# A change to a kernel

A Trainium2 kernel in raw Bass. Each change is traced through the code before it is run; then its result is given, and at the end why.

## The inputs

From the reference program:

~~~python
D_MODEL = 1024
BATCH = 1
SEQ = 256
DEPTH = 2
DEC_BATCH = 8
DEC_SEQ = 1
PAST_LEN = 2048
PAGE_SIZE = 128
GDN_HEAD_DIM = 128
GDN_HEADS = D_MODEL // GDN_HEAD_DIM
GDN_DK = GDN_HEAD_DIM
GDN_DV = GDN_HEAD_DIM
GDN_CONV = 4
GDN_CHUNK = 64
GDN_QK_W = GDN_HEADS * GDN_DK
GDN_V_W = GDN_HEADS * GDN_DV
GDN_CONV_CH = 2 * GDN_QK_W + GDN_V_W
GDN_IN_COLS = GDN_CONV_CH + GDN_V_W + 2 * GDN_HEADS
SC_WIDTH = 3
D_FF = ((8 * D_MODEL // 3) + 255) // 256 * 256
N_EXPERTS = 8
TOP_K = 2
D_FF_EXPERT = 7 * D_MODEL // 2
N_EVEN_LAYERS = (DEPTH + 1) // 2
N_ODD_LAYERS = DEPTH // 2
ALPHA = (2.0 * DEPTH) ** 0.25
BETA_INIT = (8.0 * DEPTH) ** -0.25
LN_EPS = 1e-5
NORM_EPS = 1e-6
kernel_name = 'hybrid_gdn_shortconv_moe_step'
_drawn_inputs = setup_inputs
def setup_inputs(seed: int = 0) -> dict:
    key = jax.random.key(seed)
    ks = jax.random.split(key, 24)
    nrm = lambda k, shape, s: jax.random.normal(k, shape, jnp.float32) * s
    dt = jnp.exp(jax.random.uniform(ks[9], (N_EVEN_LAYERS, GDN_HEADS), jnp.float32,
                                    minval=math.log(1e-3), maxval=math.log(1e-1)))
    return {
        'x_prompt': nrm(ks[0], (BATCH, SEQ, D_MODEL), 1.0),
        'x_sample': nrm(ks[1], (DEC_BATCH, DEC_SEQ, D_MODEL), 1.0),
        'state_gdn_S': nrm(ks[2], (N_EVEN_LAYERS, DEC_BATCH, GDN_HEADS, GDN_DK, GDN_DV), 0.1),
        'state_gdn_conv': nrm(ks[3], (N_EVEN_LAYERS, DEC_BATCH, GDN_CONV - 1, GDN_CONV_CH), 1.0),
        'state_sconv': nrm(ks[4], (N_ODD_LAYERS, DEC_BATCH, SC_WIDTH - 1, D_MODEL), 1.0),
        'ln_g': 1.0 + nrm(ks[5], (DEPTH, 2, D_MODEL), 0.02),
        'ln_b': nrm(ks[6], (DEPTH, 2, D_MODEL), 0.02),
        'gdn_w_in': nrm(ks[7], (N_EVEN_LAYERS, D_MODEL, GDN_IN_COLS), D_MODEL ** -0.5),
        'gdn_conv_w': nrm(ks[8], (N_EVEN_LAYERS, GDN_CONV, GDN_CONV_CH), GDN_CONV ** -0.5),
        'gdn_a_log': jnp.log(jax.random.uniform(ks[10], (N_EVEN_LAYERS, GDN_HEADS), jnp.float32,
                                                minval=1.0, maxval=16.0)),
        'gdn_dt_bias': dt + jnp.log(-jnp.expm1(-dt)),
        'gdn_norm_w': 1.0 + nrm(ks[11], (N_EVEN_LAYERS, GDN_DV), 0.02),
        'gdn_w_out': nrm(ks[12], (N_EVEN_LAYERS, GDN_V_W, D_MODEL), GDN_V_W ** -0.5 * BETA_INIT),
        'sc_w_in': nrm(ks[13], (N_ODD_LAYERS, D_MODEL, 3 * D_MODEL), D_MODEL ** -0.5),
        'sc_conv_w': nrm(ks[14], (N_ODD_LAYERS, SC_WIDTH, D_MODEL), SC_WIDTH ** -0.5),
        'sc_w_out': nrm(ks[15], (N_ODD_LAYERS, D_MODEL, D_MODEL), D_MODEL ** -0.5 * BETA_INIT),
        'ffn_w_gu': nrm(ks[16], (N_EVEN_LAYERS, D_MODEL, 2 * D_FF), D_MODEL ** -0.5),
        'ffn_w_down': nrm(ks[17], (N_EVEN_LAYERS, D_FF, D_MODEL), D_FF ** -0.5 * BETA_INIT),
        'moe_w_router': nrm(ks[18], (N_ODD_LAYERS, D_MODEL, N_EXPERTS), D_MODEL ** -0.5),
        'moe_w_gu': nrm(ks[19], (N_ODD_LAYERS, N_EXPERTS, D_MODEL, 2 * D_FF_EXPERT), D_MODEL ** -0.5),
        'moe_w_down': nrm(ks[20], (N_ODD_LAYERS, N_EXPERTS, D_FF_EXPERT, D_MODEL),
                          D_FF_EXPERT ** -0.5 * BETA_INIT),
    }
def setup_inputs(seed=0):
    import zlib
    import numpy as np
    out = dict(_drawn_inputs(seed))
    spreads = {}
    factors = {'gdn_norm_w': 7.139}
    for name, (base, spread) in spreads.items():
        noise = np.random.default_rng([zlib.crc32(name.encode()), seed]).standard_normal(out[name].shape)
        drawn = base * np.exp(spread * noise) if base else spread * noise
        out[name] = __import__('jax').numpy.asarray(drawn.astype(out[name].dtype))
    for name, factor in factors.items():
        out[name] = (out[name] * factor).astype(out[name].dtype)
    return out
~~~

## The kernel

This version passes the check below. Parts that the changes do not touch are left out, as marked.

~~~python
import concourse.bass as bass
from concourse import mybir
from contextlib import ExitStack
import math
D = 1024
KT = D // 128
NP, NS = 256, 8
N = NP + NS
WIDE = N + 2
HEADS = 8
CH = 128
NCH = NP // CH
# ... lines 13 to 15 left out
QT = QKV // 128
SCW = 3
FF = 2816
FT = FF // 128
EX = 8
# ... lines 21 to 24 left out
RAW, SPLIT = 7, 3
# ... lines 26 to 32 left out
DOWN0 = GU0 + 2 * FF // 256
SCI0 = DOWN0 + FF // 256
SCO0 = SCI0 + 3 * D // 256
# ... lines 36 to 38 left out
    def __init__(self, engine, semaphore, base=0):
        self.engine, self.semaphore, self.base, self.count = engine, semaphore, base, 0
# ... lines 41 to 46 left out
def hybrid_step(nc, x_prompt, x_sample, state_gdn_S, state_gdn_conv, state_sconv, ln_g, ln_b, gdn_w_in,
# ... lines 48 to 54 left out
    with ExitStack() as ctx:
# ... lines 56 to 66 left out
        def sem(name):
            return ctx.enter_context(nc.semaphore(name))
# ... lines 69 to 72 left out
        ones = place("ones", [128, 128])
# ... lines 74 to 76 left out
        vecs = place("vecs", [128, KT, 27])
# ... lines 78 to 88 left out
        utail = place("utail", [128, QT, 11])
# ... lines 90 to 104 left out
        S = place("S", [128, HEADS, 128])
# ... lines 106 to 142 left out
        hh = place("hh", [128, FT, N], F32R, at=region)
        hl = place("hl", [128, FT, N], F32R, at=region + 4 * FT * N)
        sg = place("sg", [128, 4, WIDE], at=region + 8 * FT * N)
        hf = place("hf", [128, 4, WIDE], at=region + 8 * FT * N + 16 * WIDE)
# ... lines 147 to 150 left out
        su = place("su", [128, KT, SCW - 1 + N], at=region)
        sc = place("sc", [128, KT, N], at=region + 9 * D)
# ... lines 153 to 155 left out
        yh = place("yh", [128, KT, N], F32R, at=region + 28 * D)
        yl = place("yl", [128, KT, N], F32R, at=region + 37 * D)
# ... lines 158 to 176 left out
        before = place("before", [128, EX, EX], at=tab_at + 2016)
# ... lines 178 to 193 left out
        gbw = place("gbw", [128, KT, 2, EX], at=tab_at + 3200)
# ... lines 195 to 210 left out
        bank = [ctx.enter_context(nc.psum_tensor(f"bank{i}", [128, 512], F32)) for i in range(8)]
# ... lines 212 to 214 left out
        high_ready, low_ready, slot_used = sem("high_ready"), sem("low_ready"), sem("slot_used")
# ... lines 216 to 222 left out
        const_ready, mask_ready, pool_step = sem("const_ready"), sem("mask_ready"), sem("pool_step")
        dve_step, act_step = sem("dve_step"), sem("act_step")
        xT_psum, xh_ready, xl_ready = sem("xT_psum"), sem("xh_ready"), sem("xl_ready")
        nat_T, taps_ready, ab_psum = sem("nat_T"), sem("taps_ready"), sem("ab_psum")
        proj_out, conv_done, silu_done, tail_psum, tail_sb, tail_out = (
            sem("proj_out"), sem("conv_done"), sem("silu_done"), sem("tail_psum"), sem("tail_sb"), sem("tail_out"))
# ... lines 229 to 237 left out
            sem("d_ready"), sem("e_ready"), sem("eg_ready"), sem("qs_ready"), sem("kk_psum"),
            sem("at_ready"), sem("qkp_psum"), sem("qkm_ready"), sem("tt0_ready"))
        nat_psum, nat_ready, p1_psum, p1_ready, dd_psum, t_ready = (
            sem("nat_psum"), sem("nat_ready"), sem("p1_psum"), sem("p1_ready"), sem("dd_psum"), sem("t_ready"))
        vn_psum, vn_ready, s_psum, s_ready, ks_psum, r_ready, o_psum = (
# ... lines 243 to 249 stand in the diff
            sem("var_root"), sem("scaled"), sem("x_new"))
        gate_silu, h_ready, hh_ready, hl_ready = sem("gate_silu"), sem("h_ready"), sem("hh_ready"), sem("hl_ready")
        c_copied, u_ready, sy_ready, yh_ready, yl_ready = (
            sem("c_copied"), sem("u_ready"), sem("sy_ready"), sem("yh_ready"), sem("yl_ready"))
        stail_psum, stail_sb, stail_out = sem("stail_psum"), sem("stail_sb"), sem("stail_out")
        sgb_psum, nmr_ready, onehot_ready, xf_ready = (
            sem("sgb_psum"), sem("nmr_ready"), sem("onehot_ready"), sem("xf_ready"))
# ... lines 257 to 273 left out
        for i in range(FF // 256):
            dense += [cols(ffn_w_gu[0], 256 * i), cols(ffn_w_gu[0], FF + 256 * i)]
        dense += [ffn_w_down[0, 256 * i:256 * i + 256, :].rearrange("(k p) f -> p k f", p=128) for i in range(FF // 256)]
# ... lines 277 to 280 left out
        assert len(dense) == MOE0 and MOE0 % SPLIT == 0 and EXPERT_SLOTS % RAW == 0 and EXPERT_SLOTS % SPLIT == 0
# ... lines 282 to 285 left out
        def load(eng, n, src, before=0):
            r = n % RAW
            dst = raw[:, r, :].rearrange("p (k f) -> p k f", k=src.shape[1])
            if not isinstance(before, int) or n >= RAW:
                eng.wait_ge(slot_used, before + (n - RAW + 1))
            eng.dma_start(dst, src).then_inc(raw_in[r], 16)
        def split_high(eng, n, before=0, rounds=0):
            eng.wait_ge(raw_in[n % RAW], rounds + 16 * (n // RAW + 1))
            if n >= SPLIT:
                eng.wait_ge(slot_used, before + (n - SPLIT + 1))
            eng.activation(high[:, n % SPLIT, :], raw[:, n % RAW, :], ACT.Copy).then_inc(high_ready, 1)
        def split_low(eng, n, before=0):
            eng.wait_ge(high_ready, before + (n + 1))
            eng.tensor_tensor(low[:, n % RAW, :], raw[:, n % RAW, :], high[:, n % SPLIT, :].bitcast(F32),
                              ALU.subtract).then_inc(low_ready, 1)
        def first_slot(pe, n, b, l):
            wh = high[:, n % SPLIT, :].rearrange("p (k f) -> p k f", k=KT)
# ... lines 303 to 316 left out
            last.then_inc(slot_used, 1)
        def dense_slot(pe, n, b, act_h, act_l, arrive=None, between=None, half=None):
            wh = high[:, n % SPLIT, :].rearrange("p (k f) -> p k f", k=KT)
            wl = low[:, n % RAW, :].rearrange("p (k f) -> p k f", k=KT)
            pe.wait_ge(high_ready, n + 1)
            for t in range(2):
                f = slice(128 * t, 128 * t + 128)
                out = bank[b + t][:, 0:act_h.shape[2]]
                for k in range(KT):
                    if arrive is not None and t == 0:
                        arrive(k)
                    pe.matmul(out, wh[:, k, f], act_h[:, k, :], start=k == 0, stop=False)
                    pe.matmul(out, wh[:, k, f], act_l[:, k, :], start=False, stop=False)
                    if between is not None and k % 3 != 2:
                        between(t, k - k // 3)
                if t == 0:
                    pe.wait_ge(low_ready, n + 1)
                elif half is not None:
                    half()
                for k in range(KT):
                    if between is not None and k in (3, 6):
# ... lines 338 to 343 stand in the diff
            return 4 + tt if h == 0 else (0, 1, 7)[tt]
        def dec_bank(b):
            return (1, 0, 3, 2)[b % 4]
        def order(s, c, g):
            return 4 * (s - 1) + 2 * c + g + 1
# ... lines 349 to 416 left out
        def _(pool):
            step = Steps(pool, pool_step)
            pool.memset(ident[:, :], 0.0).then_inc(pool_step, 1)
            pool.memset(ones[:, :], 1.0).then_inc(const_ready, 1)
            pool.memset(eps[:, 0:1], NORM_EPS).then_inc(const_ready, 1)
            pool.memset(eps[:, 1:2], LN_EPS).then_inc(const_ready, 1)
            step.count = 1
            step.wait()
            pool.affine_select(out=ident[:, :], in_=ident[:, :], compare_op=ALU.not_equal, fill=1.0, base=0,
                               pattern=[[-1, 128]], channel_multiplier=1).then_inc(const_ready, 1)
            pool.memset(wabh[:, :, :].bitcast(F32), 0.0)
            pool.memset(wabl[:, :, :].bitcast(F32), 0.0).then_inc(const_ready, 1)
# ... lines 429 to 456 left out
            pool.dma_start(sconv_sample[0, :, 0:SCW - 2, :], state_sconv[0, :, 1:SCW - 1, :]).then_inc(hist_out, 16)
# ... lines 458 to 494 left out
            pool.wait_ge(tail_sb, 6)
# ... lines 496 to 504 left out
            pool.memset(su[:, :, 0:SCW - 1], 0.0).then_inc(const_ready, 1)
# ... lines 506 to 515 left out
            ins.then_inc(const_ready, 1)
            pool.wait_ge(stail_sb, 2)
            pool.dma_start(sconv_prompt[0, 0, :, :], stail_nat[0:2, :]).then_inc(stail_out, 16)
            pool.dma_start(sconv_sample[0, :, SCW - 2, :], stail_nat[2:10, :]).then_inc(stail_out, 16)
            pool.wait_ge(yl_ready, 8)
# ... lines 521 to 536 left out
            pool.tensor_copy(ebase[:, :], ebase_i[:, :]).then_inc(const_ready, 1)
            pool.wait_ge(slot_used, MOE0)
# ... lines 539 to 576 left out
        def _(act):
            step = Steps(act, act_step)
            for k in range(KT):
                act.wait_ge(xT_psum, k + 1)
                act.activation(xh[:, k, :], bank[k][:, 0:N], ACT.Copy).then_inc(xh_ready, 1)
                if k == 3:
                    split_high(act, 0)
            act.wait_ge(const_ready, 5)
            act.wait_ge(nat_in, 80)
            act.activation(wabh[:, :, 0:8], wab[:, :, 0:8], ACT.Copy)
            act.activation(wabh[:, :, 32:40], wab[:, :, 8:16], ACT.Copy).then_inc(wab_ready, 1)
# ... lines 588 to 590 left out
            for i in range(2):
                act.activation(taps[:, 12 * i:12 * i + 12, :],
                               bank[4 + i][:, 0:336].rearrange("p (t c) -> p t c", c=28), ACT.Copy).then_inc(taps_ready, 1)
            act.wait_ge(taps_ready, 2)
            for n in range(OUT0):
                act.wait_ge(slot_used, n + 1)
                for t in range(2):
                    f = 2 * n + t
                    src = bank[2 * (n % 2) + t][:, 0:N]
                    if f < QT:
                        act.activation(qkv[:, f, 0:NP], src[:, 0:NP], ACT.Copy, scale=taps[:, f, 27:28]).then_inc(proj_out, 1)
                    else:
                        act.activation(zgate[:, f - QT, :], src, ACT.Copy).then_inc(proj_out, 1)
# ... lines 604 to 635 left out
                if n in (3, 5, 7, 9):
# ... lines 637 to 647 left out
                    act.activation(squares[:, :, :], squares[:, :, :], ACT.Exp, scale=-0.5).then_inc(sq_inv, 1)
# ... lines 649 to 652 left out
                    if n == 9:
                        act.wait_ge(sq_log, 9)
                        act.activation(ssq[:, :, :], ssq[:, :, :], ACT.Exp, scale=-0.5).then_inc(sq_inv, 1)
# ... lines 656 to 675 left out
            act.activation(zgate[:, :, :], zgate[:, :, :], ACT.Copy, scale=norm_w[:, 0:1]).then_inc(z_ready, 1)
            act.wait_ge(delta_ready, 1)
            act.activation(osqs[:, :, :], qkv[:, 16:24, NP:N], ACT.Square).then_inc(osq_ready, 1)
            for i in range(4):
                c, g = i // 2, i % 2
                act.wait_ge(nat_psum, 4 + i + 1)
                for h in range(4):
                    ins = act.activation(Vn[:, c, 4 * g + h, :], heads(4 * c + 2 + g)[:, h, :], ACT.Copy,
                                         scale=gcol[:, c, 1, 4 * g + h:4 * g + h + 1])
                ins.then_inc(nat_ready, 1)
            act.wait_ge(qs_ready, 1)
            for i in range(4):
                c, g = i // 2, i % 2
                act.wait_ge(nat_psum, 8 + i + 1)
                for h in range(4):
                    ins = act.activation(Kn[:, c, 4 * g + h, :], heads(4 * c + 2 + g)[:, h, :], ACT.Copy,
                                         scale=kd[:, c, 4 * g + h:4 * g + h + 1])
# ... lines 693 to 695 left out
            act.activation(deltaT[:, :], bank[2][0:HEADS * NS, 128:256], ACT.Copy).then_inc(nat_ready, 1)
            act.activation(osqs[:, :, :], bank[2][:, 0:64].rearrange("p (h b) -> p h b", h=8), ACT.Ln, scale=1.0 / 128,
                           bias=eps[:, 0:1]).then_inc(osq_log, 1)
            act.wait_ge(osq_log, 1)
            act.activation(osqs[:, :, :], osqs[:, :, :], ACT.Exp, scale=-0.5).then_inc(osq_inv, 1)
            def values(c):
                for g in range(2):
                    act.wait_ge(vn_psum, 2 * c + g + 1)
                    act.activation(P1[:, c, 4 * g:4 * g + 4, :], heads(g), ACT.Copy).then_inc(vn_ready, 1)
# ... lines 705 to 708 left out
            def out_inverse(c):
                for g in range(2):
                    act.wait_ge(osq_psum, 2 * c + g + 2)
                    act.activation(T[:, c, 4 * g:4 * g + 4, :], heads(6 + g), ACT.Ln, scale=1.0 / 128,
                                   bias=eps[:, 0:1]).then_inc(osq_log, 1)
                for g in range(2):
                    act.wait_ge(osq_log, 2 * c + g + 2)
                    act.activation(T[:, c, 4 * g:4 * g + 4, :], T[:, c, 4 * g:4 * g + 4, :], ACT.Exp, scale=-0.5).then_inc(osq_inv, 1)
            def out_high(i, hs, cs):
                act.wait_ge(on_ready, i)
                act.activation(xh[:, hs, cs], qkv[:, 16 + hs.start:16 + hs.stop, cs], ACT.Copy).then_inc(xh_ready, 1)
# ... lines 720 to 731 left out
            for n in range(OUT0, GU0):
                act.wait_ge(slot_used, n + 1)
                split_high(act, n + SPLIT)
            def norm_halves(l):
                act.activation(xhb[:, :, N:WIDE], vecs[:, :, 4 + l:5 + l].to_broadcast([128, KT, 2]), ACT.Copy).then_inc(xh_ready, 1)
                for k in range(KT):
                    act.wait_ge(xc_ready, 8 * l + k + 1)
                    act.activation(xh[:, k, :], xres[:, k, :], ACT.Copy, scale=vecs[:, k, l:l + 1]).then_inc(xh_ready, 1)
                for k in range(KT):
                    act.activation(lnsq[:, k, :], xres[:, k, :], ACT.Square).then_inc(lnsq_ready, 1)
            def norm_scale(l):
                act.preload_act_table_set("natural_log")
                act.wait_ge(var_psum, l + 1)
                act.activation(rvar[:, :], bank[5][:, 0:N], ACT.Ln, scale=1.0 / D, bias=eps[:, 1:2]).then_inc(var_inv, 1)
                act.wait_ge(var_inv, l + 1)
                act.activation(rstd[:, 0:N], rvar[:, :], ACT.Exp, scale=-0.5).then_inc(var_root, 1)
            def norm_shift(l, k):
                act.wait_ge(scaled, 8 * l + k + 1)
                act.activation(xres[:, k, :], xres[:, k, :], ACT.Identity, bias=vecs[:, k, 4 + l:5 + l]).then_inc(x_new, 1)
            def tail_rows(i):
# ... lines 752 to 776 stand in the diff
                if 1 <= i <= HEADS:
                    h = i - 1
                    act.wait_ge(sf_in[h % 2], 32 * (h // 2 + 1))
                    for b in range(NS):
                        ins = act.activation(dB[:, h % 2, b, :], dB[:, h % 2, b, :], ACT.Copy, scale=kS[:, h, b:b + 1])
                    ins.then_inc(outer_ready, 1)
            for n in range(DOWN0, SCI0):
                act.wait_ge(slot_used, n + 1)
                split_high(act, n + SPLIT)
            norm_halves(1)
# ... lines 787 to 814 stand in the diff
            act.wait_ge(log_ready, 1)
            act.activation(rstd_n[:, :], rstd_n[:, :], ACT.Exp, scale=-0.5).then_inc(rstd_ready, 1)
            act.wait_ge(nmr_ready, 1)
            act.wait_ge(const_ready, 8)
            for tt in range(3):
                for h in range(2):
                    p = 128 if tt < 2 else NS
                    act.activation(xn[0:p, tt, 512 * h:512 * h + 512], bank[row_bank(tt, h)][0:p, :], ACT.Identity,
                                   scale=rstd_n[0:p, tt:tt + 1], bias=nmr[0:p, tt:tt + 1]).then_inc(xn_ready, 1)
            act.wait_ge(top_ready, 1)
            act.activation(gates[:, :, :], gates[:, :, :], ACT.Exp).then_inc(ex_ready, 1)
            def gathered(jobs):
                for g in range(2):
                    act.wait_ge(xf_ready, jobs * 2 + (g + 1))
                    act.activation(xgh[:, 4 * g:4 * g + 4, :], xf[:, 4 * g:4 * g + 4, :], ACT.Copy).then_inc(xgh_ready, 1)
# ... lines 830 to 832 left out
            with act.Fori(0, tiles) as t:
                with act.Fori(0, EX) as e:
# ... lines 835 to 837 left out
                    def hidden_T(u):
                        act.wait_ge(ht_psum, units + (u + 1))
                        act.activation(hth[:, u % 2, :], bank[6 + u % 2][:, :], ACT.Copy).then_inc(hth_ready, 1)
                    for i in range(EXPERT_SLOTS):
                        for u in range(UNITS):
                            if i == unit_first(u) + 1:
                                act.wait_ge(slot_used, done + (MOE0 + i + 1))
# ... lines 845 to 850 left out
                        if i == EXPERT_SLOTS - 1:
                            act.wait_ge(slot_used, done + (MOE0 + i + 1))
                            act.wait_ge(y_stored, job * 16 + 16)
                            act.activation(ysb[:, 0:512], bank[4][:, :], ACT.Copy).then_inc(y_sb, 1)
                        split_high(act, MOE0 + i + SPLIT, done, rounds)
# ... lines 856 to 859 left out
            act.activation(rstd_n[:, :], rstd_n[:, :], ACT.Exp, scale=-0.5).then_inc(rstd_ready, 1)
        @block.vector
        def _(dve):
            step = Steps(dve, dve_step)
            for k in range(KT):
                dve.wait_ge(xh_ready, k + 1)
                step(dve.tensor_copy(xres[:, k, :], bank[k][:, 0:N]))
                dve.tensor_tensor(xl[:, k, :], bank[k][:, 0:N], xh[:, k, :].bitcast(F32), ALU.subtract).then_inc(xl_ready, 1)
            for n in range(SPLIT):
                split_low(dve, n)
# ... lines 870 to 875 left out
            def decay_rates():
# ... lines 877 to 882 left out
                for c in range(NCH):
                    cs = slice(CH * c, CH * c + CH)
                    dve.tensor_tensor_scan(gg[:, cs], sp[1][:, cs], sp[0][:, cs], 0.0, ALU.mult, ALU.add).then_inc(gate_ready, 1)
# ... lines 886 to 936 left out
            for n in range(OUT0):
# ... lines 938 to 942 left out
                if fs:
# ... lines 944 to 954 left out
                    for f in fs:
                        dve.tensor_copy(utail[:, f, :], bank[2 * (n % 2) + f % 2][:, NP - 3:N]).then_inc(conv_done, 1)
# ... lines 957 to 973 left out
                if n == 6:
                    decay_exponent(1)
                    dve.tensor_tensor(kd[:, :, :], gB[:, :, CH - 1::CH].rearrange("p h c -> p c h"), gcol[:, :, 0, :],
                                      ALU.subtract).then_inc(d_ready, 1)
# ... lines 978 to 1000 left out
                if n == 13:
                    dve.wait_ge(at_ready, 4)
                    for c in range(NCH):
                        for g in range(2):
# ... lines 1005 to 1008 left out
                            dve.tensor_tensor(TT[:, c, hs, :], ident[:, :].rearrange("p (o i) -> p o i", o=1)
                                              .to_broadcast([128, 4, CH]), TT[:, c, hs, :], ALU.subtract).then_inc(tt0_ready, 1)
# ... lines 1011 to 1013 left out
                if n == 15:
                    dve.wait_ge(dec_psum, 6)
                    dve.wait_ge(slot_used, n)
# ... lines 1017 to 1032 left out
            dve.tensor_tensor(qkv[:, 16:24, NP:N], osqs[:, :, :], tmpS[:, :, :], ALU.add).then_inc(delta_ready, 1)
            for s in range(1, LEVELS):
# ... lines 1035 to 1042 left out
                for c in range(NCH):
                    for g in range(2):
# ... lines 1045 to 1050 left out
                        dve.tensor_tensor(t, t, packed(4 * c + 2 + g, 1, s), ALU.subtract).then_inc(t_ready, 1)
# ... lines 1052 to 1072 left out
            def out_low(i, hs, cs):
                dve.wait_ge(xh_ready, 8 + i)
                dve.tensor_tensor(xl[:, hs, cs], qkv[:, 16 + hs.start:16 + hs.stop, cs], xh[:, hs, cs].bitcast(F32),
                                  ALU.subtract).then_inc(xl_ready, 1)
# ... lines 1077 to 1082 left out
            for g in range(2):
                dve.wait_ge(s_psum, 2 + g + 1)
                dve.tensor_tensor(S[:, 4 * g:4 * g + 4, :], S[:, 4 * g:4 * g + 4, :], heads(g), ALU.add).then_inc(s_ready, 1)
# ... lines 1086 to 1094 left out
            def add_residual(d, b):
                dve.scalar_tensor_tensor(xres[:, d, :], xres[:, d, :], ALPHA, bank[b][:, 0:N], ALU.mult, ALU.add)\
                    .then_inc(res_ready, 1)
            for n in range(OUT0, GU0):
                dve.wait_ge(slot_used, n + 1)
                for t in range(2):
                    add_residual(2 * (n - OUT0) + t, 2 * (n % 2) + t)
                if n < GU0 - 1:
                    split_low(dve, n + SPLIT)
            def norm_halves(l):
# ... lines 1105 to 1111 left out
                dve.tensor_tensor(xlb[:, :, N:WIDE], vecs[:, :, 4 + l:5 + l].to_broadcast([128, KT, 2]),
                                  xhb[:, :, N:WIDE].bitcast(F32), ALU.subtract).then_inc(xl_ready, 1)
# ... lines 1114 to 1117 left out
                for k in range(KT):
                    dve.tensor_tensor(xres[:, k, :], xres[:, k, :], mu[:, :], ALU.subtract).then_inc(xc_ready, 1)
                for k in range(KT):
                    dve.wait_ge(xh_ready, halves_base(l) + k + 2)
                    dve.scalar_tensor_tensor(xl[:, k, :], xres[:, k, :], vecs[:, k, l:l + 1], xh[:, k, :].bitcast(F32),
                                             ALU.mult, ALU.subtract).then_inc(xl_ready, 1)
# ... lines 1124 to 1129 stand in the diff
            for i in range(FF // 256):
                n = GU0 + 2 * i
                dve.wait_ge(slot_used, n + 1)
# ... lines 1133 to 1138 stand in the diff
                    r = 2 * (i % 2) + t
                    step(dve.tensor_tensor(hf[:, r, :], bank[4 * (i % 2) + 2 + t][:, 0:WIDE], rstd[:, :], ALU.mult))
                step.wait()
                for t in range(2):
                    dve.wait_ge(gate_silu, 2 * i + t + 1)
# ... lines 1144 to 1153 stand in the diff
                    norm_scale(0, 2 * i + 1)
                if 1 <= i <= HEADS:
                    h = i - 1
                    dve.wait_ge(outer_ready, h + 1)
                    for b in range(NS):
                        ins = dve.scalar_tensor_tensor(s0f[:, h % 2, b, :], s0f[:, h % 2, b, :], aS[:, h, b:b + 1],
                                                       dB[:, h % 2, b, :], ALU.mult, ALU.add)
                    ins.then_inc(s_updated, 1)
            for n in range(DOWN0, SCI0):
                if n < SCI0 - 1:
                    dve.wait_ge(slot_used, n + 1)
                    split_low(dve, n + SPLIT)
            dve.wait_ge(x_new, 8)
            for d in range(KT):
                if d < KT - 1:
                    dve.wait_ge(down_psum, d + 1)
                else:
                    dve.wait_ge(slot_used, SCI0)
                add_residual(d, d)
            norm_halves(1)
            split_low(dve, SCI0 - 1 + SPLIT)
            dve.wait_ge(var_root, 2)
            dve.wait_ge(const_ready, 6)
            for i in range(D // 256):
                n = SCI0 + 2 * i
                dve.wait_ge(slot_used, n + 1)
# ... lines 1180 to 1182 left out
                split_low(dve, n + SPLIT)
                dve.wait_ge(slot_used, n + 2)
                for t in range(2):
                    step(dve.tensor_tensor(sx[:, 2 * (i % 2) + t, :], bank[4 * (i % 2) + 2 + t][:, 0:WIDE], rstd[:, :], ALU.mult))
                step.wait()
                dve.wait_ge(c_copied, 2 * i + 2)
                for t in range(2):
                    f, x = 2 * i + t, sx[:, 2 * (i % 2) + t, :]
# ... lines 1191 to 1209 stand in the diff
                w = vecs[:, :, 8 + j:9 + j].to_broadcast([128, KT, NS])
                step(dve.tensor_tensor(tmp if j else new, row, w, ALU.mult))
                step.wait()
                if j:
                    step(dve.tensor_tensor(new, new, tmp, ALU.add))
                    step.wait()
            for i in range(D // 256):
                n = SCI0 + 2 * D // 256 + i
                dve.wait_ge(slot_used, n + 1)
                for t in range(2):
                    step(dve.tensor_tensor(sy[:, 2 * (i % 2) + t, :], bank[2 * i + t][:, 0:WIDE], rstd[:, :], ALU.mult))
                step.wait()
# ... lines 1222 to 1245 stand in the diff
                    row_stats(0)
            dve.wait_ge(const_ready, 8)
            row_stats(1)
            step.wait()
            for tt in range(3):
# ... lines 1251 to 1257 left out
            for tt in range(3):
                step(dve.scalar_tensor_tensor(over[:, 0, tt, :], sgb[:, 0, :], nmr[:, tt:tt + 1], sgb[:, 1, :], ALU.mult, ALU.add))
            dve.wait_ge(logit_psum, 1)
            step.wait()
            for tt in range(3):
                p = 128 if tt < 2 else NS
                step(dve.scalar_tensor_tensor(logits[0:p, tt, :], bank[2][0:p, 8 * tt:8 * tt + 8], rstd_n[0:p, tt:tt + 1],
                                              over[0:p, 0, tt, :], ALU.mult, ALU.add))
# ... lines 1266 to 1273 left out
            dve.tensor_tensor(gates[:, :, :], logits[:, :, :], top[:, :].rearrange("p (t o) -> p t o", o=1)
                              .to_broadcast([128, 3, EX]), ALU.subtract).then_inc(top_ready, 1)
# ... lines 1276 to 1278 left out
            step(dve.tensor_tensor(cmp_gt[:, :, :, :], cmp_gt[:, :, :, :], cmp_eq[:, :, :, :], ALU.add))
            step.wait()
            step(dve.tensor_reduce(rank[:, :, :], cmp_gt[:, :, :, :], X, ALU.add))
# ... lines 1282 to 1285 left out
            split_low(dve, MOE0 + SPLIT - 1)
# ... lines 1287 to 1289 left out
            step(dve.tensor_tensor(rank[:, :, :], bank[3][:, 0:24].rearrange("p (t e) -> p t e", t=3),
                                   ebase[:, :].rearrange("p (o e) -> p o e", o=1).to_broadcast([128, 3, EX]), ALU.add))
# ... lines 1292 to 1296 left out
            for k in range(1, TILES):
                step(dve.tensor_tensor(rank[:, :, :], rank[:, :, :], over[:, k - 1, :, :], ALU.add))
                step.wait()
            step(dve.tensor_tensor(last_at[:, :, :], rank[:, :, :], sel[:, :, :], ALU.mult))
            step(dve.tensor_scalar(first_at[:, :, :], sel[:, :, :], -65536.0, 65536.0, ALU.mult, ALU.add))
# ... lines 1302 to 1310 left out
            dve.tensor_scalar(row_i[:, :, :], row_f[:, :, :], -1.0, None, ALU.add).then_inc(rows_ready, 1)
# ... lines 1312 to 1318 left out
            dve.tensor_scalar(rounds_i[0:1, 1:2], most[0:1, 3:4], float(EX), -1.0, ALU.mult, ALU.add).then_inc(tiles_ready, 1)
# ... lines 1320 to 1339 left out
            def gathered(jobs):
# ... lines 1341 to 1346 left out
                for g in range(2):
                    dve.wait_ge(xgh_ready, jobs * 2 + (g + 1))
                    dve.tensor_tensor(xgl[:, 4 * g:4 * g + 4, :], xf[:, 4 * g:4 * g + 4, :], xgh[:, 4 * g:4 * g + 4, :].bitcast(F32),
                                      ALU.subtract).then_inc(xgl_ready, 1)
# ... lines 1351 to 1357 left out
            with dve.Fori(0, tiles) as t:
                with dve.Fori(0, EX) as e:
                    job = t * EX + e
                    done, units = job * EXPERT_SLOTS, job * UNITS
                    def hidden_T(u):
                        dve.wait_ge(hth_ready, units + (u + 1))
                        dve.tensor_tensor(htl[:, u % 2, :], bank[6 + u % 2][:, :], hth[:, u % 2, :].bitcast(F32),
                                          ALU.subtract).then_inc(htl_ready, 1)
                    for i in range(EXPERT_SLOTS):
                        for u in range(UNITS):
                            if i == unit_first(u) + 1 and u:
                                hidden_T(u - 1)
                            if i == unit_first(u) + 3:
                                dve.wait_ge(slot_used, done + (MOE0 + i + 1))
# ... lines 1372 to 1377 left out
                        if i == EXPERT_SLOTS - 1:
                            dve.wait_ge(slot_used, done + (MOE0 + i + 1))
# ... lines 1380 to 1411 left out
            for tt in (2, 0, 1):
                dve.scalar_tensor_tensor(acc[:, tt, :], acc[:, tt, :], rstd_n[:, tt:tt + 1], vec_b[:, :],
                                         ALU.mult, ALU.add).then_inc(y_ready, 1)
        @block.tensor
        def _(pe):
            pe.wait_ge(const_ready, 5)
            pe.wait_ge(x_in, 32)
            idn = ident[:, :]
# ... lines 1420 to 1559 left out
            pe.transpose(bank[2][0:HEADS * NS, 128:256], delta[:, :, :].rearrange("p h b -> p (h b)"), idn).then_inc(nat_psum, 1)
# ... lines 1561 to 1578 left out
            def out_sums(c):
                for g in range(2):
# ... lines 1581 to 1583 left out
                    pe.matmul(bank[6 + g][:, :], ones[:, :], T[:, c, 4 * g:4 * g + 4, :].rearrange("p h i -> p (h i)"),
# ... lines 1585 to 1617 left out
            def mean_sums(l, first, end):
                for k in range(first, end):
                    pe.wait_ge(res_ready, 8 * l + k + 1)
                    last = pe.matmul(bank[4][:, 0:N], ones[:, :], xres[:, k, :], start=k == 0, stop=k == KT - 1)
                if end == KT:
                    last.then_inc(mean_psum, 1)
            for n in range(OUT0, GU0):
                if n >= OUT0 + 2:
                    pe.wait_ge(res_ready, 2 * (n - OUT0) - 2)
                dense_slot(pe, n, 2 * (n % 2), xh, xl, out_arrives if n == OUT0 else None,
                           half=(lambda: mean_sums(0, 0, 6)) if n == GU0 - 1 else None)
            mean_sums(0, 6, KT)
            def variance_sums(l):
                for k in range(KT):
                    pe.wait_ge(lnsq_ready, 8 * l + k + 1)
                    last = pe.matmul(bank[5][:, 0:N], ones[:, :], lnsq[:, k, :], start=k == 0, stop=k == KT - 1)
                last.then_inc(var_psum, 1)
            for i in range(FF // 256):
                if i == 1:
                    pe.wait_ge(var_inv, 1)
# ... lines 1638 to 1648 stand in the diff
                    variance_sums(0)
# ... lines 1650 to 1663 stand in the diff
                        ds = slice(128 * d, 128 * d + 128)
                        for k in range(2):
                            pe.matmul(bank[d][:, 0:N], wh[:, k, ds], hh[:, f + k, :], start=False, stop=False)
                            pe.matmul(bank[d][:, 0:N], wh[:, k, ds], hl[:, f + k, :], start=False, stop=False)
                            last = pe.matmul(bank[d][:, 0:N], wl[:, k, ds], hh[:, f + k, :], start=False, stop=k == 1)
                        last.then_inc(down_psum if d < KT - 1 else slot_used, 1)
                        if d == KT - 2:
# ... lines 1671 to 1677 stand in the diff
                        pe.matmul(bank[d][:, 0:N], wh[:, k, ds], hl[:, f + k, :], start=False, stop=False)
                pe.wait_ge(low_ready, n + 1)
                for d in range(KT):
                    ds = slice(128 * d, 128 * d + 128)
                    for k in range(2):
                        last = pe.matmul(bank[d][:, 0:N], wl[:, k, ds], hh[:, f + k, :], start=False, stop=False)
                last.then_inc(slot_used, 1)
            mean_sums(1, 5, KT)
            for i in range(D // 256):
# ... lines 1687 to 1689 left out
                else:
                    if i == 1:
                        pe.wait_ge(var_inv, 2)
                    else:
                        pe.wait_ge(c_scaled, 2 * (i - 1))
                        pe.wait_ge(u_ready, 2 * (i - 1))
                    dense_slot(pe, SCI0 + 2 * i, 4 * (i % 2), xhb, xlb)
                dense_slot(pe, SCI0 + 2 * i + 1, 4 * (i % 2) + 2, xhb, xlb)
            for i in range(D // 256):
# ... lines 1699 to 1714 stand in the diff
                    n_tok = 128 if tt < 2 else NS
                    for q in (k, k + 1):
                        last = pe.transpose(bank[row_bank(tt, h)][0:n_tok, 128 * (q % 4):128 * (q % 4) + 128],
# ... lines 1718 to 1733 stand in the diff
            row_tiles(6)
            for tt in range(3):
                n_tok = 128 if tt < 2 else NS
                for k in range(KT):
                    last = pe.matmul(bank[2][0:n_tok, 8 * tt:8 * tt + 8], xres[:, k, 128 * tt:128 * tt + n_tok], gbw[:, k, 0, :],
                                     start=k == 0, stop=k == KT - 1)
# ... lines 1740 to 1742 left out
            for tt in range(4):
                for s in range(min(tt + 1, 3)):
                    last = pe.matmul(bank[3][:, 8 * tt:8 * tt + 8], upper[:, :] if s == tt else ones[:, :], sel[:, s, :],
# ... lines 1746 to 1749 left out
            def transpose_rows(jobs):
                pe.wait_ge(xrow_in, jobs * 16)
                for g in range(2):
                    for d in range(4):
                        ds = slice(512 * g + 128 * d, 512 * g + 128 * d + 128)
                        last = pe.transpose(heads(2 + g)[:, d, :], xrow[:, ds], idn)
# ... lines 1756 to 1768 left out
            with pe.Fori(0, tiles) as t:
                with pe.Fori(0, EX) as e:
                    job = t * EX + e
                    done, units = job * EXPERT_SLOTS, job * UNITS
                    def gate_or_up(u, w):
# ... lines 1774 to 1776 left out
                        for kh in range(2):
                            n = MOE0 + unit_first(u) + 2 * w + kh
                            wh = high[:, n % SPLIT, :].rearrange("p (k f) -> p k f", k=4)
# ... lines 1780 to 1787 left out
                            last.then_inc(slot_used, 1)
# ... lines 1789 to 1795 left out
                    def down(u):
# ... lines 1797 to 1800 left out
                        for kh in range(2):
# ... lines 1802 to 1817 left out
                            last.then_inc(slot_used, 1)
# ... lines 1819 to 1851 left out
~~~

## The check

Each version is built for the chip and then run in the instruction-level simulator with its race detector on. The run must end, and the outputs must be finite and agree with the reference within bounds. A version can fail by a data race, a semaphore race, a deadlock, NaN or inf, wrong values, a read of memory that it has not written, or a refusal by the build. The simulator fills memory that was never written with NaN and refuses most reads of bytes that still belong to an earlier tile.

## Change 1, to the kernel above

~~~diff
--- before.py
+++ after.py
@@ -243,7 +243,7 @@
             sem("vn_psum"), sem("vn_ready"), sem("s_psum"), sem("s_ready"), sem("ks_psum"), sem("r_ready"), sem("o_psum"))
         osq_ready, osq_psum, osq_log, osq_inv, on_ready = (
             sem("osq_ready"), sem("osq_psum"), sem("osq_log"), sem("osq_inv"), sem("on_ready"))
-        down_psum = sem("down_psum")
+        down_psum, tap_ready = sem("down_psum"), sem("tap_ready")
         gate_scaled, c_scaled = sem("gate_scaled"), sem("c_scaled")
         res_ready, mean_psum, xc_ready, lnsq_ready, var_psum, var_inv, var_root, scaled, x_new = (
             sem("res_ready"), sem("mean_psum"), sem("xc_ready"), sem("lnsq_ready"), sem("var_psum"), sem("var_inv"),
@@ -338,6 +338,8 @@
                         between(t, 5 + k // 3)
                     last = pe.matmul(out, wl[:, k, f], act_h[:, k, :], start=False, stop=k == KT - 1)
             last.then_inc(slot_used, 1)
+        def tail_bank(i):
+            return (2, 6, 2)[i]
         def halves_base(l):
             return 16 + 9 * l
         def row_bank(tt, h):
@@ -752,25 +754,33 @@
                 for t in range(2):
                     act.wait_ge(tail_psum, 2 * i + t + 1)
                     act.activation(tail_nat[:, 1024 * i + 512 * t:1024 * i + 512 * t + 512],
-                                   bank[4 * (i % 2) + 2 + t][0:11, :], ACT.Copy).then_inc(tail_sb, 1)
+                                   bank[tail_bank(i) + t][0:11, :], ACT.Copy).then_inc(tail_sb, 1)
+            def hidden_high(i):
+                for t in range(2):
+                    act.wait_ge(h_ready, 2 * i + t + 1)
+                    act.activation(hh[:, 2 * i + t, :], hf[:, 2 * (i % 2) + t, 0:N], ACT.Copy).then_inc(hh_ready, 1)
             norm_halves(0)
             act.wait_ge(hist_out, 48)
             tail_rows(0)
+            tail_rows(1)
             norm_scale(0)
             for i in range(FF // 256):
                 n = GU0 + 2 * i
-                if 1 <= i < 3:
-                    tail_rows(i)
+                if i == 2:
+                    tail_rows(2)
+                act.wait_ge(slot_used, n + 1)
+                split_high(act, n + SPLIT)
                 for t in range(2):
                     act.wait_ge(gate_scaled, 2 * i + t + 1)
                     g = sg[:, 2 * (i % 2) + t, :]
                     act.activation(g[:, 0:N], g[:, 0:N], ACT.Silu, bias=g[:, N:N + 1]).then_inc(gate_silu, 1)
-                act.wait_ge(slot_used, n + 1)
-                split_high(act, n + SPLIT)
-                for t in range(2):
-                    act.wait_ge(h_ready, 2 * i + t + 1)
-                    act.activation(hh[:, 2 * i + t, :], hf[:, 2 * (i % 2) + t, 0:N], ACT.Copy).then_inc(hh_ready, 1)
-                split_high(act, n + 1 + SPLIT)
+                act.wait_ge(slot_used, n + 2)
+                if i < FF // 256 - 1:
+                    split_high(act, n + 1 + SPLIT)
+                    hidden_high(i)
+                else:
+                    hidden_high(i)
+                    split_high(act, n + 1 + SPLIT)
                 if i < KT // 2:
                     norm_shift(0, 2 * i)
                     norm_shift(0, 2 * i + 1)
@@ -787,28 +797,37 @@
             norm_scale(1)
             for i in range(D // 256):
                 n = SCI0 + 2 * i
+                act.wait_ge(slot_used, n + 1)
+                split_high(act, n + SPLIT)
                 for t in range(2):
                     act.wait_ge(c_scaled, 2 * i + t + 1)
                     c = cc[:, 2 * (i % 2) + t, :]
                     act.activation(c[:, 0:N], c[:, 0:N], ACT.Identity, bias=c[:, N:N + 1]).then_inc(c_copied, 1)
-                act.wait_ge(slot_used, n + 1)
-                split_high(act, n + SPLIT)
                 act.wait_ge(slot_used, n + 2)
                 split_high(act, n + 1 + SPLIT)
-                norm_shift(1, 2 * i)
-                norm_shift(1, 2 * i + 1)
+                for t in range(2):
+                    f = 2 * i + t
+                    act.wait_ge(u_ready, f + 1)
+                    act.activation(sc[:, f, 0:NP], su[:, f, 0:NP], ACT.Copy, scale=vecs[:, f, 8:9]).then_inc(tap_ready, 1)
             for i in range(D // 256):
                 n = SCI0 + 2 * D // 256 + i
+                act.wait_ge(slot_used, n + 1)
+                if i < D // 256 - 1:
+                    split_high(act, n + SPLIT)
                 for t in range(2):
                     act.wait_ge(sy_ready, 2 * i + t + 1)
                     act.activation(yh[:, 2 * i + t, :], sy[:, 2 * (i % 2) + t, 0:N], ACT.Copy).then_inc(yh_ready, 1)
-                split_high(act, n + SPLIT)
+            split_high(act, SCO0 - 1 + SPLIT)
             for i in range(2):
                 act.wait_ge(stail_psum, i + 1)
                 act.activation(stail_nat[:, 512 * i:512 * i + 512], bank[4 + i][0:10, :], ACT.Copy).then_inc(stail_sb, 1)
+            norm_shift(1, 0)
+            norm_shift(1, 1)
             for n in range(SCO0, MOE0):
                 act.wait_ge(slot_used, n + 1)
                 split_high(act, n + SPLIT)
+                for k in range(2 * (n - SCO0) + 2, min(2 * (n - SCO0) + 4, KT)):
+                    norm_shift(1, k)
             act.preload_act_table_set("natural_log")
             act.wait_ge(var_ready, 1)
             act.activation(rstd_n[:, :], moments[:, :, 1], ACT.Ln, bias=eps[:, 1:2]).then_inc(log_ready, 1)
@@ -1124,6 +1143,11 @@
             def norm_scale(l, k):
                 dve.scalar_tensor_tensor(xres[:, k, :], xres[:, k, :], vecs[:, k, l:l + 1], rstd[:, 0:N],
                                          ALU.mult, ALU.mult).then_inc(scaled, 1)
+            def hidden_low(i):
+                for t in range(2):
+                    dve.wait_ge(hh_ready, 2 * i + t + 1)
+                    dve.tensor_tensor(hl[:, 2 * i + t, :], hf[:, 2 * (i % 2) + t, 0:N], hh[:, 2 * i + t, :].bitcast(F32),
+                                      ALU.subtract).then_inc(hl_ready, 1)
             norm_halves(0)
             split_low(dve, GU0 - 1 + SPLIT)
             dve.wait_ge(var_root, 1)
@@ -1133,6 +1157,8 @@
                 for t in range(2):
                     dve.tensor_tensor(sg[:, 2 * (i % 2) + t, :], bank[4 * (i % 2) + t][:, 0:WIDE], rstd[:, :], ALU.mult)\
                         .then_inc(gate_scaled, 1)
+                if i:
+                    hidden_low(i - 1)
                 split_low(dve, n + SPLIT)
                 dve.wait_ge(slot_used, n + 2)
                 for t in range(2):
@@ -1144,10 +1170,8 @@
                     r = 2 * (i % 2) + t
                     dve.scalar_tensor_tensor(hf[:, r, 0:N], hf[:, r, 0:N], hf[:, r, N:N + 1], sg[:, r, 0:N], ALU.add, ALU.mult)\
                         .then_inc(h_ready, 1)
-                for t in range(2):
-                    dve.wait_ge(hh_ready, 2 * i + t + 1)
-                    dve.tensor_tensor(hl[:, 2 * i + t, :], hf[:, 2 * (i % 2) + t, 0:N], hh[:, 2 * i + t, :].bitcast(F32),
-                                      ALU.subtract).then_inc(hl_ready, 1)
+                if i == FF // 256 - 1:
+                    hidden_low(i)
                 split_low(dve, n + 1 + SPLIT)
                 if i < KT // 2:
                     norm_scale(0, 2 * i)
@@ -1191,19 +1215,15 @@
                     dve.scalar_tensor_tensor(su[:, f, SCW - 1:], x[:, 0:N], x[:, N:N + 1], cc[:, 2 * (i % 2) + t, 0:N],
                                              ALU.add, ALU.mult).then_inc(u_ready, 1)
                 dve.wait_ge(u_ready, 2 * i + 2)
-                for j in range(SCW):
-                    if j:
+                split_low(dve, n + 1 + SPLIT)
+                dve.wait_ge(tap_ready, 2 * i + 2)
+                for j in range(1, SCW):
+                    if j > 1:
                         step.wait()
                     for t in range(2):
                         f = 2 * i + t
                         u, w, o = su[:, f, j:j + NP], vecs[:, f, 8 + j:9 + j], sc[:, f, 0:NP]
-                        if j == 0:
-                            step(dve.tensor_scalar(o, u, w, None, ALU.mult))
-                        else:
-                            step(dve.scalar_tensor_tensor(o, u, w, o, ALU.mult, ALU.add))
-                split_low(dve, n + 1 + SPLIT)
-                norm_scale(1, 2 * i)
-                norm_scale(1, 2 * i + 1)
+                        step(dve.scalar_tensor_tensor(o, u, w, o, ALU.mult, ALU.add))
             new, tmp = sc[:, :, NP:N], sconv_tmp[:, 0:KT, :]
             for j in range(SCW):
                 row = vecs[:, :, 11 + 8 * j:19 + 8 * j] if j < SCW - 1 else su[:, :, SCW - 1 + NP:]
@@ -1222,24 +1242,31 @@
                 for t in range(2):
                     f, y = 2 * i + t, sy[:, 2 * (i % 2) + t, :]
                     dve.scalar_tensor_tensor(y[:, 0:N], y[:, 0:N], y[:, N:N + 1], sc[:, f, :], ALU.add, ALU.mult).then_inc(sy_ready, 1)
+                if i < D // 256 - 1:
+                    split_low(dve, n + SPLIT)
                 for t in range(2):
                     f = 2 * i + t
                     dve.wait_ge(yh_ready, f + 1)
                     dve.tensor_tensor(yl[:, f, :], sy[:, 2 * (i % 2) + t, 0:N], yh[:, f, :].bitcast(F32), ALU.subtract)\
                         .then_inc(yl_ready, 1)
-                split_low(dve, n + SPLIT)
+            norm_scale(1, 0)
+            norm_scale(1, 1)
+            split_low(dve, SCO0 - 1 + SPLIT)
             def row_stats(h):
                 for tt in range(3):
                     p = 128 if tt < 2 else NS
                     dve.wait_ge(xn_psum, 3 * h + tt + 1)
                     step(dve.bn_stats(stats[0:p, tt, h, :], bank[row_bank(tt, h)][0:p, :]))
             for n in range(SCO0, MOE0):
+                for k in range(2 * (n - SCO0) + 2, min(2 * (n - SCO0) + 4, KT)):
+                    norm_scale(1, k)
                 dve.wait_ge(slot_used, n + 1)
+                dve.wait_ge(x_new, 8 + 2 * (n - SCO0) + 2)
                 for t in range(2):
                     add_residual(2 * (n - SCO0) + t, 2 * ((n - SCO0) % 2) + t)
                 if n < MOE0 - 1:
                     split_low(dve, n + SPLIT)
-                if n == SCO0:
+                if n == SCO0 + 1:
                     dve.wait_ge(sgb_psum, 1)
                     step(dve.tensor_copy(sgb[:, :, :], bank[7][:, 0:16].rearrange("p (a e) -> p a e", a=2)))
                 if n == SCO0 + 2:
@@ -1638,11 +1665,11 @@
                 if i >= 2:
                     pe.wait_ge(gate_scaled, 2 * (i - 1))
                     pe.wait_ge(h_ready, 2 * (i - 1))
-                if i < 3:
+                for j in ((0, 1), (), (2,))[i] if i < 3 else ():
                     for b in range(2):
                         for t in range(4):
-                            last = pe.transpose(bank[4 * (i % 2) + 2 + b][0:11, 128 * t:128 * t + 128],
-                                                utail[:, 8 * i + 4 * b + t, :], idn)
+                            last = pe.transpose(bank[tail_bank(j) + b][0:11, 128 * t:128 * t + 128],
+                                                utail[:, 8 * j + 4 * b + t, :], idn)
                         last.then_inc(tail_psum, 1)
                 if i == 0:
                     first_slot(pe, GU0, 0, 0)
@@ -1650,14 +1677,14 @@
                 else:
                     dense_slot(pe, GU0 + 2 * i, 4 * (i % 2), xhb, xlb)
                 if i < 3:
-                    pe.wait_ge(tail_sb, 2 * i + 2)
+                    pe.wait_ge(tail_sb, 2 * (i + 1))
                 dense_slot(pe, GU0 + 2 * i + 1, 4 * (i % 2) + 2, xhb, xlb)
-            pe.wait_ge(hl_ready, FT)
             for n in range(DOWN0, SCI0):
                 wh = high[:, n % SPLIT, :].rearrange("p (k f) -> p k f", k=2)
                 wl = low[:, n % RAW, :].rearrange("p (k f) -> p k f", k=2)
                 pe.wait_ge(high_ready, n + 1)
                 f = 2 * (n - DOWN0)
+                pe.wait_ge(hl_ready, f + 2)
                 if n == SCI0 - 1:
                     pe.wait_ge(low_ready, n + 1)
                     for d in range(KT):
@@ -1671,7 +1698,9 @@
                             pe.wait_ge(res_ready, 8 + 5)
                             mean_sums(1, 0, 5)
                     continue
-                for d in range(KT):
+                for d in (4, 5, 6, 7, 0, 1, 2, 3):
+                    if n == DOWN0 and d == 0:
+                        pe.wait_ge(h_ready, FT)
                     ds = slice(128 * d, 128 * d + 128)
                     for k in range(2):
                         pe.matmul(bank[d][:, 0:N], wh[:, k, ds], hh[:, f + k, :], start=f + k == 0, stop=False)
@@ -1699,16 +1728,11 @@
                 pe.wait_ge(c_scaled, 6 if i < 2 else 8)
                 pe.wait_ge(u_ready, 6 if i < 2 else 8)
                 dense_slot(pe, SCI0 + 2 * D // 256 + i, 2 * i, xhb, xlb)
-            pe.wait_ge(sy_ready, 8)
+            pe.wait_ge(sy_ready, 6)
             for i in range(2):
                 for t in range(4):
                     last = pe.transpose(bank[4 + i][0:10, 128 * t:128 * t + 128], su[:, 4 * i + t, NP:NP + 10], idn)
                 last.then_inc(stail_psum, 1)
-            pe.wait_ge(const_ready, 7)
-            for k in range(KT):
-                last = pe.matmul(bank[7][:, 0:16], ones[:, :], gbw[:, k, :, :].rearrange("p a e -> p (a e)"),
-                                 start=k == 0, stop=k == KT - 1)
-            last.then_inc(sgb_psum, 1)
             def row_tiles(k):
                 h = k // 4
                 for tt in range(3):
@@ -1718,16 +1742,24 @@
                                             xres[:, q, 128 * tt:128 * tt + n_tok], idn)
                     if k % 4 == 2:
                         last.then_inc(xn_psum, 1)
-            pe.wait_ge(yl_ready, 8)
+            def y_arrives(k):
+                pe.wait_ge(yl_ready, k + 1)
             for n in range(SCO0, MOE0):
                 i = n - SCO0
+                if i == 1:
+                    pe.wait_ge(const_ready, 7)
+                    pe.wait_ge(sy_ready, 8)
+                    for k in range(KT):
+                        last = pe.matmul(bank[7][:, 0:16], ones[:, :], gbw[:, k, :, :].rearrange("p a e -> p (a e)"),
+                                         start=k == 0, stop=k == KT - 1)
+                    last.then_inc(sgb_psum, 1)
                 if i >= 2:
                     pe.wait_ge(res_ready, 16 + 2 * i - 2)
                 if i == 3:
                     pe.wait_ge(stail_sb, 2)
                     row_tiles(0)
                     row_tiles(2)
-                dense_slot(pe, n, 2 * (i % 2), yh, yl)
+                dense_slot(pe, n, 2 * (i % 2), yh, yl, y_arrives if i == 0 else None)
             pe.wait_ge(res_ready, 22)
             row_tiles(4)
             pe.wait_ge(res_ready, 24)
~~~

### Trace

1. Hunks in order.
 - Adds semaphore `tap_ready`.
 - Adds `tail_bank` = (2, 6, 2).
 - ACT: `tail_rows(1)` moves before the gate/up loop. `split_high` moves ahead of Silu and of the new `hidden_high`, except in the last trip.
 - ACT short-conv: the first tap is written to `sc`, and `norm_shift(1, ·)` moves into the output projection.
 - DVE: `hidden_low(i - 1)` is deferred by one trip. The conv starts at j=1 after `tap_ready`. `norm_scale(1, ·)` moves later, with a new `x_new` wait and a later `sgb` copy.
 - PE: tails 0 and 1 are transposed at i=0. The `hl_ready, FT` wait becomes per slot. The down-projection bank order becomes 4,5,6,7,0,1,2,3 with an `h_ready` wait at d=0. The `sy_ready` wait drops to 6, the bank-7 sums move to i=1, and `y_arrives` is new.

2. Tail banks. At i=0 PE writes banks 2,3 and 6,7. `tail_rows(0)` and `tail_rows(1)` bring `tail_sb` to 4. PE waits 2 before banks 2,3 are reused (i=0), 4 before banks 6,7 (i=1), and 6 at i=2 after tail 2 went to banks 2,3. Tail 2 follows `h_ready` 2, so the i=0 up read of banks 2,3 is over. ACT waits `tail_psum` 1 to 4 before `norm_scale(0)`, and PE issues those transposes before its first gate slot, so no cycle forms. The placement of `tail_nat` is left out.

3. Gate/up progress. Does ACT wait on a DVE step that waits on ACT? Trip 0: ACT splits GU0+3 after slot GU0, and DVE scales the gate after the same slot. ACT Silu follows. ACT then splits GU0+4 and waits `h_ready` 1,2, which DVE posts after `gate_silu`. Trip 1: DVE's `hidden_low(0)` waits `hh_ready` 2, posted at the end of ACT's trip 0, before ACT needs anything from DVE's trip 1. In trip 10 ACT runs `hidden_high(10)` first and DVE `hidden_low(10)` before `split_low(n+1+SPLIT)`. The orders match; there is no deadlock.

4. `hf` reuse. Rows 2*((i-1)%2)+t of trip i-1 are read by `hidden_low(i-1)` in trip i and rewritten in trip i+1. That subtraction waits `hh_ready`, so ACT's read is over as well. This closes.

5. Down projection, first slot n = DOWN0 = GU0+22. Its operands: `pe.wait_ge(hl_ready, f + 2)` gives 2, and `hl` follows `hh` for tiles 0 and 1. At the last slot f=20 and the wait is 22 = FT. Operands are ordered.

6. Which banks does that slot overwrite, and who read them last? Trip 10 used banks 0 to 3 (10%2=0). Trip 9 used banks 4,5 for gate and 6,7 for up. DVE reads the latter in `step(dve.tensor_tensor(hf[:, r, :], bank[4 * (i % 2) + 2 + t]...` after slot GU0+20 is counted, and only then posts `h_ready` 19 and 20. The removed `pe.wait_ge(hl_ready, FT)` covered all of it. The new `pe.wait_ge(h_ready, FT)` stands at d == 0, which is the fifth bank in the order 4,5,6,7,0. So banks 4 to 7 are written ahead of it.

7. Does any remaining PE wait cover trip 9?
 - At i=10 the waits are `gate_scaled` and `h_ready` 2*(10-1) = 18, which is trip 8.
 - Slots GU0+20 and GU0+21 wait `low_ready` up to GU0+22. `split_low(GU0+21)` is the `split_low(dve, n + SPLIT)` of trip 9 (18+3=21), which stands before that trip's wait for slot n+2 and its up read.
 - Slot DOWN0 waits `high_ready` DOWN0+1. `split_high(GU0+22)` is `split_high(act, n + 1 + SPLIT)` of ACT's trip 9 (18+4=22). After the change that precedes `hidden_high(9)`; before the change it followed the `h_ready` waits.
 - ACT had by then waited `gate_scaled` 20, so banks 4,5 are ordered through ACT. It had waited `h_ready` only to 18, so banks 6,7 are not.
 - `hl_ready` 2 belongs to trip 0 of the hidden rows.
 - The `low_ready` wait for DOWN0 itself comes after the d loop.

8. Could slot counts or loads supply the edge? `slot_used` is raised by PE itself. `load` waits only for `slot_used`, and `split_high` for `raw_in` and `slot_used`; none carries DVE's trip-9 up read. Two gate/up slots of matmuls do lie between, so in ordinary timing DVE finishes earlier, but that is timing and not an edge. The Trainium skill's PSUM page says a TensorE write and a VectorE access on one bank and quadrant must be guarded by semaphore, and that the hardware does not arbitrate. Banks 6 and 7 at DOWN0, d = 6 and 7, are therefore unordered against the trip-9 DVE read. Slot DOWN0+1 would be safe: its `high_ready` comes from ACT's trip 10, after `hidden_high(9)`.

9. Short-conv tap. ACT reads `su[:, f, 0:NP]`, whose columns 0,1 come from the Pool memset and the rest from DVE. ACT waits `u_ready` f+1, and DVE waited `const_ready` 6 before posting it, so both writers are covered. `tap_ready` reaches 2i+2 before DVE's j=1; j=2 follows `step.wait()`. DVE's `split_low(n+1+SPLIT)` precedes the tap wait, and ACT's matching `split_high` precedes its tap. The `sc` bytes overlap the old `hh`, whose PE reads end before slot SCI0, and ACT waited beyond that. This closes.

10. Stail and sums. Banks 4,5 were last read for `sy` tiles 4,5, so `sy_ready` 6 suffices. Bank 7 is written at i=1 after `sy_ready` 8. DVE copies `sgb` at SCO0+1 before `res_ready` 22 is posted at SCO0+2, and row tiles reach bank 7 only after that wait. `y_arrives` waits `yl_ready` k+1, and each `yl` follows its `yh`; the t=0 pass finishes all k before t=1.

11. Output projection. `norm_scale(1, 0..1)` precedes `norm_shift(1, 0..1)`, giving `x_new` 10. At SCO0 DVE scales k=2,3 and waits 10; ACT shifts them after its slot wait, giving 12, which DVE needs at SCO0+1. The last need is 8+6+2 = 16, met by eight shifts. No cycle.

12. Weighing. Deadlock, operand and initialisation suspicions close. What remains is step 7: PE's first down-projection slot overwrites banks 6,7 with no semaphore path from the trip-9 DVE reads of them. A detector that orders accesses by semaphore edges meets this on every schedule. One that looks only at simulated overlap might miss it, and then values would be right. The forecast is a data race on those two PSUM banks.

Verdict before the run: it fails with a data race (chance of passing: 27 in 100).

### Result

The version failed with a data race.

~~~text
PsumBankConflict: PSUM bank conflict (core 0): PE WRITE(bank6) and the earlier DVE READ(bank6) both use PSUM bank 6, partitions 0-31, and nothing orders them: the earlier instruction is DVE instruction #510 and engine PE is only synchronized with DVE instructions through #509.
Prior Instruction I-3071 : DVE TensorTensor wait:S[slot_used]>=40 out=[dt.float32@hf_113_set+532:[[1064, 128], [1, 266]]] in=[dt.float32@bank6_set:[[512, 128], [1, 266]], dt.float32@rstd_109_set:[[266, 128], [1, 266]]] op=AluOpType.mult  update:S[dve_step]++1
Current Instruction I-6762 :  PE Matmult out=[dt.float32@bank6_set:[[512, 128], [1, 264]]] in=[dt.float32r@hh_110_set:[[5808, 128], [1, 264]], dt.float32r@high_50_set+768:[[6144, 128], [1, 128]]] start_tensor_calc=True stop_tensor_calc=False tile_size=(128, 128) tile_position=(0, 0) 
~~~

## Trying a fix

Step 7 found this fault: DVE #510, waiting `slot_used` 40, is trip 9's bank-6 up read; PE, synchronized through #509, overwrites that bank with `hh`. A repair can supply `h_ready` 20 before banks 6 and 7, leaving banks 4 and 5 free to start.

~~~diff
--- before.py
+++ after.py
@@ -1700,4 +1700,6 @@
                     continue
                 for d in (4, 5, 6, 7, 0, 1, 2, 3):
+                    if n == DOWN0 and d == 6:
+                        pe.wait_ge(h_ready, FT - 2)
                     if n == DOWN0 and d == 0:
                         pe.wait_ge(h_ready, FT)
~~~

DVE posts `h_ready` 20 after `step.wait()` has covered both trip-9 up reads, so one wait at d = 6 orders banks 6 and 7. DVE needs only gate/up slots and ACT's Silu to reach 20, so no cycle forms. Later increments follow on DVE in order, as with the existing waits. The remaining risk is a second fault past this point, in the short-conv or output-projection changes; steps 9 to 11 argue against it. Chance of passing: 86 in 100.

The patched version passed the check.

The pass confirms that `h_ready` 20 before bank 6 supplies the missing order, and no second fault appears in this check; the patched version was not run on a chip. This cures the fault. The wait also orders banks 6 and 7 after the later product into `hf`, which is a little more than their reads need. The forecast's "needs only gate/up slots and ACT's Silu" is false: `hidden_low` also waits `hh_ready`, and `split_low` waits `high_ready`. The counts waited for up to `h_ready` 20 are posted without slot DOWN0, so there is still no cycle.

## Why change 1 failed

The deciding rule comes from the Trainium skill's PSUM page: the hardware does not arbitrate between a TensorE write and a VectorE read on one bank and quadrant, so a semaphore must order them. Before the change, `pe.wait_ge(hl_ready, FT)` stood ahead of every down-projection slot and covered these reads. A chip has no ordering either; an actual overlap can raise the collision error and give DVE wrong data. How often they would overlap was not run.

The trace in hindsight. Steps 6 and 7 decided it, and they hold: the `h_ready` wait stands at the fifth bank, and PE's remaining waits reach only trip 8 for the up read. The GU0+20 in step 6's "after slot GU0+20 is counted" is the value of `slot_used` that slot index GU0+19 brings, the 40 in the message. The message settles the doubt left in step 12, whether the detector follows edges or simulated overlap: it reports that "nothing orders them".

Step 2 left the placement of `tail_nat` open because its line is left out. The patched version's pass shows that the tail, short-conv and output-projection parts, steps 2 and 9 to 11, hide no fault that this check reports.

To carry over. When one wait for a whole stage is split into waits per slot and the PSUM bank order is changed, check for each bank, in the new order, that a wait before its first write covers, directly or through another engine, the last access of that bank by another engine, not only that the matmul's operands are ready.
